# A change to a kernel

A Trainium2 kernel in Tile. Each change is traced through the code before it is run; then its result is given, and at the end why.

## The inputs

From the reference program:

~~~python
D_MODEL = 1024
BATCH = 1
SEQ = 256
DEPTH = 2
MIX_WIDTH = 2 * D_MODEL
HEAD_DIM = 128
HGRN_WIDTH = MIX_WIDTH // 2
NSA_WIDTH = MIX_WIDTH - HGRN_WIDTH
HGRN_HEADS = HGRN_WIDTH // HEAD_DIM
NSA_HEADS = NSA_WIDTH // HEAD_DIM
NSA_KV_GROUPS = 2
NSA_HEADS_PER_GROUP = NSA_HEADS // NSA_KV_GROUPS
KV_WIDTH = NSA_KV_GROUPS * HEAD_DIM
N_BRANCHES = 3
HGRN_CHUNK = 64
CMP_BLOCK = 32
CMP_STRIDE = 16
SEL_BLOCK = 64
N_SELECT = 16
WINDOW = 512
Q_BLOCK = 128
ROPE_THETA = 500000.0
ROT_DIM = HEAD_DIM // 4
NORM_EPS = 1e-6
FORCE_SCORE = 1e4
IN_SPLITS = (HGRN_WIDTH, HGRN_WIDTH, HGRN_WIDTH, HGRN_WIDTH,
             NSA_WIDTH, KV_WIDTH, KV_WIDTH, KV_WIDTH, KV_WIDTH, KV_WIDTH, KV_WIDTH,
             NSA_HEADS * N_BRANCHES, NSA_WIDTH)
IN_COLS = sum(IN_SPLITS)
kernel_name = "hgrn2_nsa_parallel_hybrid"
_drawn_inputs = setup_inputs
def setup_inputs(seed: int = 0) -> dict:
    key = jax.random.key(seed)
    k = jax.random.split(key, 16)
    def nrm(kk, shape, scale):
        return jax.random.normal(kk, shape, jnp.float32) * scale
    L, D = CMP_BLOCK, HEAD_DIM
    return {
        "x": nrm(k[0], (BATCH, SEQ, D_MODEL), 1.0),
        "pre_norm": 1.0 + nrm(k[1], (DEPTH, D_MODEL), 0.02),
        "post_norm": 1.0 + nrm(k[2], (DEPTH, D_MODEL), 0.02),
        "w_in": nrm(k[3], (DEPTH, D_MODEL, IN_COLS), D_MODEL ** -0.5),
        "hgrn_lb_logits": nrm(k[4], (DEPTH, HGRN_WIDTH), 0.5),
        "hgrn_out_norm": 1.0 + nrm(k[5], (DEPTH, HEAD_DIM), 0.02),
        "cmp_pos_k": nrm(k[6], (DEPTH, L, D), 0.1),
        "cmp_w1_k": nrm(k[7], (DEPTH, L * D, D), (L * D) ** -0.5),
        "cmp_b1_k": nrm(k[8], (DEPTH, D), 0.01),
        "cmp_w2_k": nrm(k[9], (DEPTH, D, D), D ** -0.5),
        "cmp_pos_v": nrm(k[10], (DEPTH, L, D), 0.1),
        "cmp_w1_v": nrm(k[11], (DEPTH, L * D, D), (L * D) ** -0.5),
        "cmp_b1_v": nrm(k[12], (DEPTH, D), 0.01),
        "cmp_w2_v": nrm(k[13], (DEPTH, D, D), D ** -0.5),
        "w_out": nrm(k[14], (DEPTH, MIX_WIDTH, D_MODEL), MIX_WIDTH ** -0.5),
    }
def setup_inputs(seed=0):
    import zlib
    import numpy as np
    out = dict(_drawn_inputs(seed))
    spreads = {}
    factors = {'cmp_pos_k': 8.0, 'cmp_b1_k': 64.0, 'cmp_b1_v': 8.0}
    for name, (base, spread) in spreads.items():
        noise = np.random.default_rng([zlib.crc32(name.encode()), seed]).standard_normal(out[name].shape)
        drawn = base * np.exp(spread * noise) if base else spread * noise
        out[name] = __import__('jax').numpy.asarray(drawn.astype(out[name].dtype))
    for name, factor in factors.items():
        out[name] = (out[name] * factor).astype(out[name].dtype)
    return out
~~~

## The kernel

This version passes the check below. Parts that the changes do not touch are left out, as marked.

~~~python
import heapq
import numpy as np
from contextlib import ExitStack
import concourse.bass as bass
import concourse.tile as tile
import concourse.bacc as bacc
from concourse import mybir
from concourse.bass_utils import run_bass_kernel_spmd
F32 = mybir.dt.float32
F32R = mybir.dt.float32r
U8 = mybir.dt.uint8
BF = mybir.dt.bfloat16
AF = mybir.ActivationFunctionType
OP = mybir.AluOpType
AX = mybir.AxisListType
D = 1024
T = 256
DEPTH = 2
HD = 128
NH = 8
G = 2
KT = D // 128
NT = T // 128
NCMP = 15
RH = 16
EPS = 1e-6
NEG = -1e30
C_HQ, C_HF, C_HI, C_HZ, C_NQ = 0, 1024, 2048, 3072, 4096
C_KC, C_KS, C_KW, C_NG, C_NZ = 5120, 5632, 6144, 6656, 6680
SCALE = HD ** -0.5
LEVELS = (1, 2, 4, 8, 16, 32)
CTW = 544
SAFE = 1e-35
UW = 1072
RING = 8
LAG = 6.0
CS = (0.0, 3.0)
CP = (2.0, 3.0)
# ... lines 39 to 41 left out
LQ = 4.0
LK = 8.0
LH = 10.0
PW = 7.0
PS = 48.0
def shape_tables():
    def rope(pos, scale):
        inv = np.float32(500000.0) ** (np.float32(-2.0) * np.arange(RH, dtype=np.float32) / np.float32(32))
        ang = pos.astype(np.float32)[:, None] * inv.astype(np.float32)[None, :]
        c = np.cos(ang.astype(np.float64)).astype(np.float32)
        s = np.sin(ang.astype(np.float64)).astype(np.float32)
        return np.concatenate([c, c, -s, s], axis=1) * np.float32(scale)
    t = np.arange(T)
    j = np.arange(128)
    parts = [np.eye(128, dtype=np.float32)]
    for scale in (SCALE, 1.0):
        r = rope(t, scale)
        parts.append(r[:128])
        parts.append(r[128:])
    e = 16 * np.arange(NCMP) + 31
    rc = np.zeros((128, 64), np.float32)
    rc[:NCMP] = rope(e, 1.0)
    parts.append(rc)
    for a in range(NT):
        cm = np.where(e[None, :] <= (a * 128 + j)[:, None], 0.0, NEG)
        parts.append(np.concatenate([cm, np.full((128, 1), NEG / 10)], axis=1).astype(np.float32))
    sel = np.zeros((128, 2, 30), np.float32)
    for part in range(2):
        for a in range(2):
            for g in range(G):
                for n in range(NCMP):
                    sel[34 * part + 16 * g + n + a, a, 15 * g + n] = 1.0
            sel[34 * part + 32 + a, a, :] = 1.0
    parts.append(sel.reshape(128, 60))
    f = np.concatenate(parts, axis=1).astype(np.float32)
    f = np.ascontiguousarray(np.pad(f, ((0, 0), (0, CTW - f.shape[1]))))
    causal = np.where(j[None, :] <= j[:, None], 0.0, NEG).astype(np.float32)
    block = ((j[:, None] // 64 == j[None, :] // 64) & (j[:, None] <= j[None, :])).astype(np.float32)
    f2 = np.ascontiguousarray(np.concatenate([causal, block], axis=1))
    ms = []
    for b in LEVELS:
        tt = np.concatenate([np.arange(x + b, x + 2 * b) for x in range(0, 128, 2 * b)])
        ms.append((j[:, None] // (2 * b) == tt[None, :] // (2 * b)) & (j[:, None] % (2 * b) < b))
    m = np.ascontiguousarray(np.concatenate(ms, axis=1).astype(np.float32))
    return f, f2, m
def build(ctx, tc, A, out):
    nc = tc.nc
    V, S, P = nc.vector, nc.scalar, nc.tensor
    cp = ctx.enter_context(tc.tile_pool(name="cp", bufs=1))
    wp = ctx.enter_context(tc.tile_pool(name="wp", bufs=1))
    sp = ctx.enter_context(tc.tile_pool(name="sp", bufs=2))
    pp = ctx.enter_context(tc.tile_pool(name="pp", bufs=1, space=bass.MemoryType.PSUM))
    def bank(tag, bufs):
        return pp.tile([128, 512], F32, name="ps_" + tag, tag=tag, bufs=bufs)
    def mmb():
        return bank("mm", 3)
    def sb_():
        return bank("s", 2)
    def tb():
        return bank("t", 2)
    def ob():
        return bank("o", 1)
    clock, heap, count = [0.0], [], [0]
    def later(lag, fn, ch):
        heapq.heappush(heap, (clock[0] + lag, count[0], ch, fn))
        count[0] += 1
    def tick(us):
        clock[0] += us
        while heap and heap[0][0] <= clock[0]:
            heapq.heappop(heap)[3]()
    def flush(*chs):
        while any(h[2] in chs for h in heap):
            due = min(h for h in heap if h[2] in chs)
            heap.remove(due)
            heapq.heapify(heap)
            due[3]()
    def quad(a, g, dt):
        return wp.tile([128, 4, 128], dt, name="q%d%d" % (a, g), tag="q%d%d" % (a, g), bufs=1)
    def slot(tag, dt=F32):
        return wp.tile([128, 1088 if tag in ("N0", "N1") else 1024], dt, name="s" + tag, tag=tag, bufs=1)
    def small(shape, nm, bufs=2):
        return sp.tile(shape, F32, name=nm, tag=nm, bufs=bufs)
    dp = ctx.enter_context(tc.tile_pool(name="dp", bufs=1, space=bass.MemoryType.DRAM))
    xs = dp.tile([T, D], F32, name="xs")
    def load_x(l, tiles=range(NT), parts=1):
        src = A["x"][0] if l == 0 else xs
        r = []
        n = D // parts
        for a in tiles:
            t = slot("B%d" % (2 + a))[:, :D]
            for q in range(parts):
                nc.sync.dma_start(out=t[:, q * n:(q + 1) * n], in_=src[a * 128:(a + 1) * 128, q * n:(q + 1) * n])
            r.append(t)
        return r
    def load_bc(tag, src, l):
        g = slot(tag)[:, :D]
        nc.sync.dma_start(out=g, in_=src[l:l + 1, :].to_broadcast([128, D]))
        return [g[:, 0:512], g[:, 512:1024]]
    def in_group(l, c0, n):
        w = A["w_in"][l].rearrange("(k p) n -> p k n", p=128)
        return [(w[:, 2 * u:2 * u + 2, c0:c0 + n], (2, n)) for u in range(KT // 2)]
    def in_pairs(l, c0):
        w = A["w_in"][l].rearrange("(k p) n -> p k n", p=128)
        return [(w[:, 4 * u:4 * u + 4, c0 + 256 * h:c0 + 256 * h + 256], (4, 256)) for h in range(2) for u in range(2)]
    def cmp_units(l, nm):
        w = A[nm][l].rearrange("(a r d) o -> d r a o", a=2, r=16)
        return [(w[:, 4 * u:4 * u + 4], (4, 2, 128)) for u in range(4)]
    def out_units(l):
        w = A["w_out"][l].rearrange("(k p) n -> p k n", p=128)
        return [(w[:, k, :], (D,)) for k in range(2 * KT)]
# ... lines 152 to 154 left out
        plan += in_pairs(l, C_HF) + in_pairs(l, C_HF + 512)
        plan += in_pairs(l, C_KC) + in_group(l, C_KW, 536) + cmp_units(l, "cmp_w1_k")
        plan += in_group(l, C_KS, 512) + cmp_units(l, "cmp_w1_v")
        plan += in_pairs(l, C_HQ) + in_pairs(l, C_HQ + 512)
        plan += in_group(l, C_HI, 512) + in_group(l, C_HI + 512, 512)
        plan += in_group(l, C_HZ, 512) + in_group(l, C_HZ + 512, 512)
        plan += in_pairs(l, C_NZ) + in_pairs(l, C_NZ + 512)
        plan += out_units(l)
    class Ring:
        def __init__(self):
            self.made, self.taken, self.used = [], 0, 0
            self.split, self.lag = [], 0.0
        def convert(self, n):
            while len(self.split) < n:
                raw, hi, lo, shaped = self.made[len(self.split)]
                S.copy(out=hi, in_=raw)
                V.tensor_tensor(out=lo, in0=raw, in1=hi.bitcast(F32), op=OP.subtract)
                self.split.append((shaped(hi), shaped(lo)))
        def fill(self, n=RING):
            while len(self.made) < min(len(plan), self.used + n):
                src, dims = plan[len(self.made)]
                w = int(np.prod(dims))
                self.convert(len(self.made) - 2)
                raw = wp.tile([128, UW], F32, name="raw", tag="raw", bufs=3)[:, :w]
                hi = wp.tile([128, UW], F32R, name="whi", tag="whi", bufs=RING)[:, :w]
                lo = wp.tile([128, UW], F32R, name="wlo", tag="wlo", bufs=RING)[:, :w]
                def shaped(t, dims=dims):
                    if len(dims) == 3:
                        return t.rearrange("p (a b c) -> p a b c", a=dims[0], b=dims[1])
                    if len(dims) == 2:
                        return t.rearrange("p (a b) -> p a b", a=dims[0])
                    return t
                if len(dims) == 3:
                    for a in range(dims[1]):
                        nc.sync.dma_start(out=shaped(raw)[:, :, a, :], in_=src[:, :, a, :])
                else:
                    nc.sync.dma_start(out=shaped(raw), in_=src)
                self.made.append((raw, hi, lo, shaped))
                if self.lag:
                    later(self.lag, lambda n=len(self.made): self.convert(n), "w")
                else:
                    self.convert(len(self.made))
        def take(self, n):
            self.convert(self.taken + n)
            r = self.split[self.taken:self.taken + n]
            assert len(r) == n
            self.taken += n
            return r
        def done(self, n):
            self.used += n
            self.fill()
    ct = cp.tile([128, CTW], F32, name="ct")
    ident = ct[:, 0:128]
    rope_q = [ct[:, 128 + 64 * a:192 + 64 * a] for a in range(NT)]
    rope_k = [ct[:, 256 + 64 * a:320 + 64 * a] for a in range(NT)]
    rope_c = ct[:, 384:448]
    cmask = [ct[:, 448 + 16 * a:464 + 16 * a] for a in range(NT)]
    sel = ct[:, 480:540].rearrange("p (a n) -> p a n", a=2)
    cm3 = cp.tile([128, 384], BF, name="cm3")
    posh = cp.tile([128, 128], F32R, name="posh")
    posl = cp.tile([128, 128], F32R, name="posl")
    colT = cp.tile([128, 32], F32, name="colT")
    lb = cp.tile([128, 2, NH], F32, name="lb")
    w2 = cp.tile([128, 2, 128], F32, name="w2")
    eps_t = cp.tile([128, 1], F32, name="eps_t")
    eps_w = cp.tile([128, 1], F32, name="eps_w")
    pat = cp.tile([128, 1024], U8, name="pat")
    mask64 = cp.tile([128, 128], U8, name="mask64")
    fl = cp.tile([128, DEPTH * 2], F32, name="fl")
    act3 = cp.tile([128, G, 96], F32, name="act3")
    pcs = cp.tile([128, 4, 96], F32, name="pcs")
    ATt = cp.tile([128, 2048], F32, name="ATt")
    AT = [ATt[:, 1024 * i:1024 * (i + 1)].rearrange("p (x t) -> p x t", x=8) for i in range(2)]
    kTh = cp.tile([128, G, 528], F32R, name="kTh")
    kTl = cp.tile([128, G, 528], F32R, name="kTl")
    def consts():
        nc.sync.dma_start(out=ct, in_=A["ct"])
    def consts2():
        rows = sp.tile([128, 128], F32, name="rows", tag="st", bufs=2)
        prow = sp.tile([128, 128], F32, name="prow", tag="st", bufs=2)
        m2 = sp.tile([128, 256], F32, name="m2", tag="st", bufs=2)
        nc.sync.dma_start(out=m2, in_=A["ct2"])
        nc.gpsimd.memset(cm3, 0.0)
        nc.gpsimd.memset(rows, 0.0)
        nc.gpsimd.memset(ATt, 0.0)
        nc.gpsimd.memset(act3, 0.0)
        nc.gpsimd.memset(pcs, 0.0)
        for t in (kTh, kTl):
            nc.gpsimd.memset(t[:, :, 271:272].bitcast(F32), 0.0)
        nc.gpsimd.memset(pat, 0.0)
        nc.gpsimd.memset(pat.rearrange("p (b t) -> p b t", t=32)[:, :, 0:1], 1.0)
        for i, nm in enumerate(("cmp_b1_k", "cmp_b1_v", "hgrn_out_norm")):
            nc.sync.dma_start(out=rows[2 * i:2 * i + 2, :], in_=A[nm])
        nc.sync.dma_start(out=rows[6:22, :], in_=A["hgrn_lb_logits"].rearrange("l (h p) -> (l h) p", p=128))
        for i, nm in enumerate(("cmp_pos_k", "cmp_pos_v")):
            nc.sync.dma_start(out=prow[64 * i:64 * i + 64, :], in_=A[nm].rearrange("l j d -> (l j) d"))
        ps = tb()
        P.transpose(out=ps[:, 0:128], in_=prow, identity=ident)
        P.transpose(out=ps[:, 128:256], in_=rows, identity=ident)
        V.tensor_copy(out=posh, in_=ps[:, 0:128])
        V.tensor_tensor(out=posl, in0=ps[:, 0:128], in1=posh.bitcast(F32), op=OP.subtract)
        V.tensor_copy(out=colT, in_=ps[:, 128:160])
        V.tensor_copy(out=mask64, in_=m2[:, 128:256])
        V.tensor_copy(out=cm3[:, 128:256], in_=m2[:, 0:128])
        lower_bound()
    def lower_bound():
# ... lines 261 to 264 left out
        V.tensor_tensor(out=m, in0=z0, in1=z1, op=OP.max)
        V.tensor_tensor(out=e[:, 0, :], in0=z0, in1=m, op=OP.subtract)
        V.tensor_tensor(out=e[:, 1, :], in0=z1, in1=m, op=OP.subtract)
        S.activation(out=e, in_=e, func=AF.Exp)
        V.tensor_tensor(out=s, in0=e[:, 0, :], in1=e[:, 1, :], op=OP.add)
        V.reciprocal(out=s, in_=s)
        V.tensor_tensor(out=e, in0=e, in1=s[:, None, :].to_broadcast([128, 2, NH]), op=OP.mult)
        V.tensor_tensor(out=s, in0=e[:, 0, :], in1=e[:, 1, :], op=OP.add)
        V.tensor_tensor(out=s, in0=s, in1=e[:, 0, :], op=OP.subtract)
        V.tensor_scalar(out=lb[:, 0, :], in0=s, scalar1=0.0, scalar2=None, op0=OP.max)
        V.tensor_scalar(out=lb[:, 1, :], in0=lb[:, 0, :], scalar1=-1.0, scalar2=1.0, op0=OP.mult, op1=OP.add)
    Hhi = cp.tile([128, NT, KT, 128], F32R, name="Hhi")
    Hlo = cp.tile([128, NT, KT, 128], F32R, name="Hlo")
    N = [None, None]
    qlo = cp.tile([128, NT, NH, 128], F32R, name="qlo")
    Qh, OT = {}, {}
    vhi = cp.tile([128, NT, 2, T], F32R, name="vhi")
    vlo = cp.tile([128, NT, 2, T], F32R, name="vlo")
    vcs = cp.tile([128, G, HD], F32R, name="vcs")
    gt = cp.tile([128, NT, NH, 3], F32, name="gt")
    def rstd_of(ss, n, width, nm):
        r = small([128, width], nm)
        S.activation(out=r, in_=ss, func=AF.Sqrt, bias=eps_t, scale=1.0 / n)
        V.reciprocal(out=r, in_=r)
        return r
    def norm_in(xa, a, gpre, tag, lag):
        h = slot(tag)[:, :D]
        ss = small([128, 2], "ss")
        for q in range(2):
            S.activation(out=h[:, q * 512:(q + 1) * 512], in_=xa[:, q * 512:(q + 1) * 512], func=AF.Square,
                         accum_out=ss[:, q:q + 1])
        V.tensor_tensor(out=ss[:, 0:1], in0=ss[:, 0:1], in1=ss[:, 1:2], op=OP.add)
        r = rstd_of(ss[:, 0:1], D, 1, "r1")
        for q in range(2):
            V.scalar_tensor_tensor(out=h[:, q * 512:(q + 1) * 512], in0=xa[:, q * 512:(q + 1) * 512], scalar=r,
                                   in1=gpre[q], op0=OP.mult, op1=OP.mult)
        def turn_h():
            for q in range(2):
                ps = tb()
                for k in range(4):
                    P.transpose(out=ps[:, k * 128:(k + 1) * 128],
                                in_=h[:, (4 * q + k) * 128:(4 * q + k + 1) * 128], identity=ident)
                hi = Hhi[:, a, 4 * q:4 * q + 4, :].rearrange("p k t -> p (k t)")
                lo = Hlo[:, a, 4 * q:4 * q + 4, :].rearrange("p k t -> p (k t)")
                S.copy(out=hi, in_=ps)
                V.tensor_tensor(out=lo, in0=ps, in1=hi.bitcast(F32), op=OP.subtract)
        if lag:
            later(lag, turn_h, "n")
        else:
            turn_h()
    def mm_a(ps, un, u, a, c, n):
        for i in range(2):
            k = 2 * u + i
            hh, hl = Hhi[:, a, k, :], Hlo[:, a, k, :]
            wh, wl = (t[:, i, c:c + n] for t in un)
            P.matmul(out=ps, lhsT=hh, rhs=wh, start=k == 0, stop=False)
            P.matmul(out=ps, lhsT=hh, rhs=wl, start=False, stop=False)
            P.matmul(out=ps, lhsT=hl, rhs=wh, start=False, stop=k == KT - 1)
        tick(6 * n / 2400.0)
    def mm_b(ps, un, u, c):
        for i in range(4):
            k = 4 * u + i
            hh, hl = Hhi[:, :, k, :], Hlo[:, :, k, :]
            wh, wl = (t[:, i, c:c + 128] for t in un)
            P.matmul(out=ps, lhsT=wh, rhs=hh, start=k == 0, stop=False)
            P.matmul(out=ps, lhsT=wh, rhs=hl, start=False, stop=False)
            P.matmul(out=ps, lhsT=wl, rhs=hh, start=False, stop=k == KT - 1)
            if i % 2:
                tick(6 * 256 / 2400.0)
    def rope(dst, src, tab, n, scale, rows=128):
        t = small([128, n, 32], "rt%d" % n)[:rows]
        S.activation(out=dst[:, :, 32:], in_=src[:, :, 32:], func=AF.Copy, scale=scale)
        c = tab[:rows, None, 0:32].to_broadcast([rows, n, 32])
        s0 = tab[:rows, None, 32:48].to_broadcast([rows, n, 16])
        s1 = tab[:rows, None, 48:64].to_broadcast([rows, n, 16])
        V.tensor_tensor(out=t, in0=src[:, :, 0:32], in1=c, op=OP.mult)
        V.tensor_tensor(out=dst[:, :, 0:16], in0=src[:, :, 16:32], in1=s0, op=OP.mult)
        V.tensor_tensor(out=dst[:, :, 16:32], in0=src[:, :, 0:16], in1=s1, op=OP.mult)
        V.tensor_tensor(out=dst[:, :, 0:32], in0=dst[:, :, 0:32], in1=t, op=OP.add)
    def a_pair(ring, evac, lag):
        units, ps = [], {}
        for n in range(8 + lag):
            for a, i in ((0, n), (1, n - lag)):
                if not 0 <= i < 8:
                    continue
                if a == 0:
                    units += ring.take(1)
                g, u = divmod(i, 4)
                if u == 0:
                    ps[a, g] = mmb()
                mm_a(ps[a, g], units[i], u, a, 0, 512)
                if a:
                    ring.done(1)
                if u == 3:
                    evac(a, g, ps[a, g])
    def b_group(ring, evac):
        for hp in range(2):
            un = ring.take(2)
            ps = mmb()
            for i in range(2):
                for u in range(2):
                    mm_b(ps[:, i * 256:(i + 1) * 256], un[u], u, i * 128)
                    if i:
                        ring.done(1)
            evac(hp, ps)
    def nq_evac(a, g, ps):
        st = sp.tile([128, 4, 128], F32, name="st", tag="st", bufs=2)
        rope(st, ps.rearrange("p (h d) -> p h d", h=4), rope_q[a], 4, SCALE)
        def turn_q():
            tp = tb()
            for h in range(4):
                P.transpose(out=tp[:, h * 128:(h + 1) * 128], in_=st[:, h, :], identity=ident)
            Qh[a, g] = quad(a, g, F32R)
            hi = Qh[a, g].rearrange("p h t -> p (h t)")
            lo = qlo[:, a, 4 * g:4 * g + 4, :].rearrange("p h t -> p (h t)")
            S.copy(out=hi, in_=tp)
            V.tensor_tensor(out=lo, in0=tp, in1=hi.bitcast(F32), op=OP.subtract)
        later(LQ, turn_q, "q")
    def nz(ring):
        for g in range(2):
            held = []
            def evac(hp, ps):
                held.append(ps)
                if hp == 0:
                    return
                flush("a%d" % g)
                for i in range(2):
                    z = small([128, 512], "st")
                    S.activation(out=z, in_=held[i], func=AF.Silu)
                    for a in range(NT):
                        ov = OT[a, g][:, 2 * i:2 * i + 2, :]
                        V.tensor_tensor(out=ov, in0=z.rearrange("p (h a t) -> p h a t", h=2, a=2)[:, :, a], in1=ov,
                                        op=OP.mult)
                if g:
                    S.activation(out=eps_w, in_=z[:, 0:1], func=AF.Sqrt, bias=eps_t, scale=0.0)
            b_group(ring, evac)
    def nsplit():
        for a in range(NT):
            for g in range(2):
                zv = OT[a, g]
                hi, lo = Hhi[:, a, 4 * g:4 * g + 4, :], Hlo[:, a, 4 * g:4 * g + 4, :]
                S.copy(out=hi, in_=zv)
                V.tensor_tensor(out=lo, in0=zv, in1=hi.bitcast(F32), op=OP.subtract)
    def kcvc(l, ring):
        kcs = []
        def evac(i, ps):
            KC = slot("N%d" % i, F32R).rearrange("p (r c) -> p r c", c=68)
            src = ps.rearrange("p (g m r) -> p g m r", g=2, r=16)
            hi = KC[:, :, 0:32].rearrange("p r (g m) -> p g m r", g=2)
            lo = KC[:, :, 34:66].rearrange("p r (g m) -> p g m r", g=2)
            for g in range(G):
                S.copy(out=hi[:, g], in_=src[:, g])
                V.tensor_tensor(out=lo[:, g], in0=src[:, g], in1=hi[:, g].bitcast(F32), op=OP.subtract)
            for c0, p_ in ((32, posh), (66, posl)):
                pv = p_[:, (2 * i + l) * 32:(2 * i + l + 1) * 32].rearrange("p (a r) -> p r a", a=2)
                V.tensor_copy(out=KC[:, :, c0:c0 + 2], in_=pv.bitcast(F32))
            kcs.append(KC)
        b_group(ring, evac)
        return kcs
    def compress(l, i, ring, KC):
        un = ring.take(4)
        yp = sb_()
        for r in range(16):
            wh, wl = (t[:, r % 4].rearrange("p a o -> p (a o)") for t in un[r // 4])
            P.matmul(out=yp[0:68, 0:256], lhsT=KC[:, r, :], rhs=wh, start=r == 0, stop=False)
            P.matmul(out=yp[0:68, 0:256], lhsT=KC[:, r, :], rhs=wl, start=False, stop=r == 15)
            if r % 4 == 3:
                ring.done(1)
            tick(2 * 256 / 2400.0)
        ys = small([128, 256], "st")
        act = small([128, 30], "ca")
        S.copy(out=ys[0:68], in_=yp[0:68, 0:256])
        def sums():
            y1 = tb()
            for a in range(2):
                P.matmul(out=y1[:, 0:30], lhsT=ys[0:68, a * 128:(a + 1) * 128], rhs=sel[0:68, a, :],
                         start=a == 0, stop=a == 1)
            S.activation(out=act, in_=y1[:, 0:30], func=AF.Silu, bias=colT[:, 2 * i + l:2 * i + l + 1])
            if i:
                S.activation(out=eps_w, in_=act[:, 0:1], func=AF.Exp, scale=0.0)
                a3 = act3.rearrange("p g (c n) -> p g c n", c=3)
                S.copy(out=a3[:, :, :, 0:NCMP], in_=act.rearrange("p (g n) -> p g n", g=2)[:, :, None, :]
                       .to_broadcast([128, 2, 3, NCMP]))
            later(L2[i], second, "c")
        def second():
            y2 = tb()
            n = 96 if i else NCMP
            for g in range(G):
                lhs = act3[:, g, :] if i else act[:, g * 15:(g + 1) * 15]
                P.matmul(out=y2[0:n, g * 128:(g + 1) * 128], lhsT=lhs, rhs=w2[:, i, :], start=True, stop=True)
            y2v = y2[0:n, 0:256].rearrange("p (g d) -> p g d", g=2)
            if i:
                S.copy(out=vcs[0:96], in_=y2v)
                V.tensor_tensor(out=vcs[32:64], in0=y2v[32:64], in1=vcs[32:64].bitcast(F32), op=OP.subtract)
                return
            kst = sp.tile([128, 2, 128], F32, name="kst", tag="st", bufs=2)
            rope(kst[0:NCMP], y2v, rope_c, 2, 1.0, NCMP)
            def third():
                tp = tb()
                for g in range(G):
                    P.transpose(out=tp[:, g * 128:g * 128 + NCMP], in_=kst[0:NCMP, g, :],
                                identity=ident[0:NCMP, 0:NCMP])
                split_k(256, NCMP, tp.rearrange("p (g n) -> p g n", g=4)[:, 0:2, 0:NCMP])
            later(L3, third, "c")
        later(L1[i], sums, "c")
    def split_k(o, n, src):
        S.copy(out=kTh[:, :, o:o + n], in_=src)
        V.tensor_tensor(out=kTl[:, :, o:o + n], in0=src, in1=kTh[:, :, o:o + n].bitcast(F32), op=OP.subtract)
    KOFF = ((128, 0), (272, 400))
    def keys(a, br, ps):
        kst = sp.tile([128, 2, 128], F32, name="kst", tag="st", bufs=2)
        rope(kst, ps.rearrange("p (g d) -> p g d", g=2), rope_k[a], 2, 1.0)
        def turn_k():
            tp = tb()
            for g in range(G):
                P.transpose(out=tp[:, g * 128:(g + 1) * 128], in_=kst[:, g, :], identity=ident)
            o = KOFF[br][a]
            split_k(o, 128, tp[:, 0:256].rearrange("p (g t) -> p g t", g=2))
        later(LK, turn_k, "k")
    def vals(a, br, ps):
        hi, lo = vhi[:, a, br, :], vlo[:, a, br, :]
        S.copy(out=hi, in_=ps)
        V.tensor_tensor(out=lo, in0=ps, in1=hi.bitcast(F32), op=OP.subtract)
    def kv_s(ring):
        un = ring.take(4)
        for a in range(NT):
            ps = mmb()
            for u in range(4):
                mm_a(ps, un[u], u, a, 0, 512)
                if a:
                    ring.done(1)
            keys(a, 0, ps[:, 0:256])
            vals(a, 0, ps[:, 256:512])
    def kv_w(ring):
        un = ring.take(4)
# ... lines 500 to 511 left out
    def attend(a, g):
# ... lines 513 to 526 left out
            def qk(out, k0, k1):
                P.matmul(out=out, lhsT=qh, rhs=kTh[:, g, k0:k1], start=True, stop=False)
                P.matmul(out=out, lhsT=qh, rhs=kTl[:, g, k0:k1], start=False, stop=False)
                P.matmul(out=out, lhsT=ql, rhs=kTh[:, g, k0:k1], start=False, stop=True)
# ... lines 531 to 550 left out
        def cmp_exp():
            m = small([128, 4], "cm")
            V.tensor_reduce(out=m, in_=pc, axis=AX.X, op=OP.max)
            V.tensor_tensor(out=pc, in0=pc, in1=m[:, :, None].to_broadcast([128, 4, 16]), op=OP.subtract)
            S.activation(out=pc, in_=pc, func=AF.Exp)
# ... lines 556 to 569 left out
        def turn_c():
            box["pcT"] = sp.tile([128, 512], F32R, name="pcT", tag="st", bufs=2)
            tp = tb()
            for h in range(4):
                P.transpose(out=tp[0:96, h * 128:(h + 1) * 128], in_=pcs[:, h, :], identity=ident)
            S.copy(out=box["pcT"][0:96], in_=tp[0:96])
        def turn_p(turn, hp, k):
            PT = slot("%s%d" % ("NB"[g], turn % 2), F32R)[:, 0:1024].rearrange("p (x y) -> p x y", x=2)
            kp = nk - 1 - k
            tp = tb()
            for b in range(2):
                c = (kp if b == 0 else k) * 128
                for i in range(2):
                    P.transpose(out=tp[:, (b * 2 + i) * 128:(b * 2 + i + 1) * 128],
                                in_=Pm[2 * hp + i][:, b, c:c + 128], identity=ident)
            S.copy(out=PT[:, 0, :], in_=tp)
            V.tensor_tensor(out=PT[:, 1, :], in0=tp, in1=PT[:, 0, :].bitcast(F32), op=OP.subtract)
            PTs[hp, k] = PT
        def values(hp, k):
# ... lines 589 to 592 left out
            PT = PTs.pop((hp, k))
# ... lines 594 to 608 left out
        for n, st in enumerate(steps):
# ... lines 610 to 613 left out
    def attention(wait, span):
# ... lines 615 to 627 left out
        step = span / sum(w for w, ch, f in seq)
        for w, ch, f in seq:
            later(wait, f, ch)
            wait += w * step
    HT = (("A0", "A1", "A2", "A3"), ("B0", "B1", "B2", "B3"))
    def hgrn_fk(l, c, ring, F, K, scaled):
        def evac(hp, ps):
            s = slice(hp * 512, hp * 512 + 512)
            S.activation(out=F[:, s], in_=ps, func=AF.Sigmoid)
            S.activation(out=K[:, s], in_=ps, func=AF.Sigmoid, scale=-1.0)
            if l > 0:
                for i in range(2):
                    h = 4 * c + 2 * hp + i
                    s1 = slice(hp * 512 + i * 256, hp * 512 + (i + 1) * 256)
                    S.activation(out=F[:, s1], in_=F[:, s1], func=AF.Identity, scale=lb[:, 1, h:h + 1],
                                 bias=lb[:, 0, h:h + 1])
                    if scaled:
                        V.tensor_scalar(out=K[:, s1], in0=K[:, s1], scalar1=lb[:, 1, h:h + 1], scalar2=None,
                                        op0=OP.mult)
        b_group(ring, evac)
    def hgrn_fast(l, c, ring):
        F, C, K, Q = (slot(t)[:, 0:1024] for t in HT[c])
# ... lines 650 to 673 left out
        def forward():
            V.tensor_copy(out=fs.rearrange("p u x y -> p (u x y)"), in_=Fb[:, :, 0])
            V.memset(Fb[:, :, 0:1], 0.0)
            V.tensor_tensor_scan(out=C, data0=F, data1=pat, initial=0.0, op0=OP.mult, op1=OP.add)
# ... lines 678 to 697 left out
        def backward():
            V.tensor_tensor_scan(out=Q[:, 0:1023][:, ::-1], data0=F[:, 1:1024][:, ::-1],
                                 data1=K1[:, 1:1024][:, ::-1], initial=kf[:, 31:32], op0=OP.mult, op1=OP.add)
        def scale():
            V.tensor_tensor(out=K, in0=K, in1=Q, op=OP.mult)
        def refs():
            V.tensor_copy(out=base[:, :, :, 0], in_=fs[:, :, :, 0])
            V.tensor_tensor(out=base[:, :, :, 1], in0=fs[:, :, :, 0], in1=gc[:, 0], op=OP.mult)
            V.tensor_tensor(out=p64, in0=base[:, :, :, 1], in1=ce[:, :, :, 1], op=OP.mult)
            V.tensor_copy(out=mx[:, :, 0, :], in_=b4[:, :, 1, 0, :])
            V.tensor_tensor(out=mx[:, :, 1, :], in0=b4[:, :, 1, 1, :],
                            in1=p4[:, :, 1, 0:1].to_broadcast([128, 4, 2]), op=OP.mult)
            V.tensor_tensor(out=kx[:, :, 0], in0=c4[:, :, 0, 0, 1], in1=p4[:, :, 0, 1], op=OP.mult)
            V.tensor_copy(out=kx[:, :, 1], in_=c4[:, :, 0, 1, 1])
        def lower_keys():
            K4 = K.rearrange("p (h a x t) -> p h a x t", h=4, a=2, x=2)
            V.tensor_tensor(out=k64.rearrange("p (u t) -> p u t", u=8),
                            in0=K.rearrange("p (u x t) -> p u x t", u=8, x=2)[:, :, 0, :],
                            in1=ce[:, :, 0, 1:2].to_broadcast([128, 8, 64]), op=OP.mult)
            V.tensor_tensor(out=kxt.rearrange("p (h x t) -> p h x t", h=4, x=2), in0=K4[:, :, 0],
                            in1=kx[:, :, :, None].to_broadcast([128, 4, 2, 64]), op=OP.mult)
# ... lines 719 to 722 left out
            def q_evac(hp, ps):
                s = slice(hp * 512, hp * 512 + 512)
                V.tensor_tensor(out=Q[:, s], in0=ps, in1=C[:, s], op=OP.mult)
# ... lines 726 to 737 left out
            def block(hp):
                ps = sb_()
                for i in range(4):
                    b = 4 * hp + i
                    P.matmul(out=ps[:, i * 128:(i + 1) * 128], lhsT=K[:, b * 128:(b + 1) * 128],
                             rhs=Q[:, b * 128:(b + 1) * 128], start=True, stop=True)
                V.copy_predicated(out=AT[c][:, 4 * hp:4 * hp + 4, :],
                                  mask=mask64[:, None, :].to_broadcast([128, 4, 128]),
                                  data=ps.rearrange("p (i t) -> p i t", i=4))
            def level64():
                ps = sb_()
                for b in range(8):
                    P.matmul(out=ps[0:64, b * 64:(b + 1) * 64], lhsT=k64[:, b * 64:(b + 1) * 64],
                             rhs=q64[:, b * 64:(b + 1) * 64], start=True, stop=True)
                S.copy(out=AT[c][0:64, :, 64:128], in_=ps[0:64].rearrange("p (u t) -> p u t", u=8))
# ... lines 753 to 755 left out
    AXs = [None]
    def cross(kt, qt, st, c):
        ps = sb_()
        for i in range(4):
            P.matmul(out=ps[:, i * 128:(i + 1) * 128], lhsT=kt[:, i * st:i * st + 128],
                     rhs=qt[:, i * st:i * st + 128], start=True, stop=True)
        if c == 0:
            AXs[0] = slot("A3")
        S.copy(out=AXs[0][:, c * 512:(c + 1) * 512], in_=ps)
# ... lines 765 to 768 left out
            def q_evac(hp, ps):
                s = slice(hp * 512, hp * 512 + 512)
                S.copy(out=qd[:, s], in_=ps)
                V.tensor_tensor(out=QP[:, s], in0=ps, in1=Pf[:, s], op=OP.mult)
# ... lines 773 to 808 left out
    def hgrn_o(l, vi):
        ax = AXs[0].rearrange("p (c i t) -> p c i t", c=2, i=4)
        ss = small([128, NT, 8], "hss")
        sq = slot("A2")
        def mix(a, c):
# ... lines 814 to 823 left out
            for i in range(4):
                S.activation(out=sq[:, i * 128:(i + 1) * 128], in_=ov[:, i, :], func=AF.Square,
                             accum_out=ss[:, a, 4 * c + i:4 * c + i + 1])
        def norm():
            r = small([128, NT, 8], "hr")
            S.activation(out=r, in_=ss, func=AF.Sqrt, bias=eps_t, scale=1.0 / HD)
            V.reciprocal(out=r, in_=r)
            rs[0] = r
        rs = [None]
        for n, (a, c) in enumerate(((0, 0), (0, 1), (1, 0), (1, 1))):
            later(3.0 + 1.5 * n, lambda a=a, c=c: mix(a, c), "o")
        later(9.5, norm, "o")
        return rs
    def hi(ring):
        flush("h0", "h1")
        vi = [slot("A0"), slot("A1")]
        def evac(a, g, ps):
            S.copy(out=vi[a][:, g * 512:(g + 1) * 512], in_=ps)
        a_pair(ring, evac, 3)
        return vi
    def hz(l, ring, rs):
        held = {}
        def evac(a, c, ps):
            held[a, c] = ps
            if c == 0:
                return
            flush("o", "a0")
            N[a] = [slot("N%d" % (2 * a + i), F32R)[:, 0:1024].rearrange("p (k t) -> p k t", k=NH) for i in range(2)]
            zg = slot("A2")
            for c in range(2):
                S.activation(out=zg[:, c * 512:(c + 1) * 512], in_=held[a, c], func=AF.Silu)
            for c in range(2):
                og = sp.tile([128, 4, 128], F32, name="og", tag="st", bufs=2)
                for i in range(4):
                    V.scalar_tensor_tensor(out=og[:, i, :], in0=AT[c][:, 2 * i + a, :],
                                           scalar=rs[0][:, a, 4 * c + i:4 * c + i + 1],
                                           in1=zg[:, (4 * c + i) * 128:(4 * c + i + 1) * 128],
                                           op0=OP.mult, op1=OP.mult)
                later(2.5 + 1.5 * c, lambda c=c, og=og: turn_o(a, c, og), "u")
        def turn_o(a, c, og):
            tp = tb()
            for i in range(4):
                P.transpose(out=tp[:, i * 128:(i + 1) * 128], in_=og[:, i, :], identity=ident)
            hi_, lo_ = (t[:, 4 * c:4 * c + 4, :].rearrange("p k t -> p (k t)") for t in N[a])
            gn = colT[:, 4 + l:5 + l]
            S.activation(out=hi_, in_=tp, func=AF.Copy, scale=gn)
            V.scalar_tensor_tensor(out=lo_, in0=tp, scalar=gn, in1=hi_.bitcast(F32), op0=OP.mult, op1=OP.subtract)
        a_pair(ring, evac, 8)
    def mm_o(ps, hi, lo, un, c, first, last):
        wh, wl = (t[:, c * 512:(c + 1) * 512] for t in un)
        P.matmul(out=ps, lhsT=hi, rhs=wh, start=first, stop=False)
        P.matmul(out=ps, lhsT=hi, rhs=wl, start=False, stop=False)
        P.matmul(out=ps, lhsT=lo, rhs=wh, start=False, stop=last)
        tick(3 * 512 / 2400.0)
    def finish(l, a, y, xa, gpost, gpre):
        yn = slot("A%d" % (2 * a))[:, :D]
        sq = small([128, 512], "st")
        ss = small([128, 2], "yss")
        for c in range(2):
            s = slice(c * 512, (c + 1) * 512)
            S.activation(out=sq, in_=y[c], func=AF.Square, accum_out=ss[:, c:c + 1])
            V.tensor_tensor(out=yn[:, s], in0=y[c], in1=gpost[c], op=OP.mult)
        V.tensor_tensor(out=ss[:, 0:1], in0=ss[:, 0:1], in1=ss[:, 1:2], op=OP.add)
        r = rstd_of(ss[:, 0:1], D, 1, "r1")
        for c in range(2):
            s = slice(c * 512, (c + 1) * 512)
            V.scalar_tensor_tensor(out=xa[:, s], in0=yn[:, s], scalar=r, in1=xa[:, s], op0=OP.mult, op1=OP.add)
            dst = out[0] if l == DEPTH - 1 else xs
            nc.sync.dma_start(out=dst[a * 128:(a + 1) * 128, s], in_=xa[:, s])
        if l < DEPTH - 1:
            norm_in(xa, a, gpre, "A%d" % (2 * a + 1), 8.0 if a == 0 else 0)
    def out_proj(l, ring):
        xr = load_x(l)
        gpost = load_bc("B1", A["post_norm"], l)
        gpre = load_bc("B0", A["pre_norm"], l + 1) if l + 1 < DEPTH else None
        y = [[mmb(), mmb()], [mmb(), ob()]]
        for k in range(8):
            un = ring.take(1)[0]
            for a in range(NT):
                for c in range(2):
                    mm_o(y[a][c], N[a][0][:, k, :], N[a][1][:, k, :], un, c, k == 0, False)
            ring.done(1)
        un = ring.take(8)
        for a in range(NT):
            if a == 0 or l == DEPTH - 1:
                order = [(k, c) for c in range(2) for k in range(8)]
            else:
                order = [(k, c) for k in range(8) for c in range(2)]
            for k, c in order:
                mm_o(y[a][c], Hhi[:, a, k, :], Hlo[:, a, k, :], un[k], c, False, k == 7)
                if a == 1 and c == 1:
                    ring.done(1)
            finish(l, a, y[a], xr[a], gpost, gpre)
    def layers(general):
        ring = Ring()
        lm = None
        if not general:
            V.memset(eps_t, EPS)
            S.activation(out=eps_w, in_=eps_t, func=AF.Sqrt)
        grow = slot("B0")[0:1, :D]
        ones = slot("B4")[0:1, 0:128]
        V.memset(ones, 1.0)
        nc.sync.dma_start(out=grow, in_=A["pre_norm"][0:1, :])
        xr = load_x(0, (0,), 2)
        gpre = [mmb(), mmb()]
        for q in range(2):
            P.matmul(out=gpre[q], lhsT=ones, rhs=grow[:, q * 512:(q + 1) * 512], start=True, stop=True)
        if general:
            lf = slot("B1")[:, 0:384]
            lm = pat[:, 0:384]
            nc.sync.dma_start(out=lf, in_=A["lm"])
            V.tensor_copy(out=lm, in_=lf)
        else:
            consts()
        ring.fill(2)
        norm_in(xr[0], 0, gpre, "A1", 0)
        xr += load_x(0, (1,), 1)
        ring.fill(4)
        norm_in(xr[1], 1, gpre, "A3", 0)
        ring.fill()
        ring.lag = LAG
        if not general:
            consts2()
        for l in range(DEPTH):
            a_pair(ring, nq_evac, 8 if l else 4)
            rests = []
            for c in range(2):
                if general:
                    rests.append(hgrn_general(l, c, ring, lm))
                else:
                    if l and c == 0:
                        nc.gpsimd.memset(ATt, 0.0)
                    rests.append(hgrn_fast(l, c, ring))
            for i, nm in enumerate(("cmp_w2_k", "cmp_w2_v")):
                nc.sync.dma_start(out=w2[:, i, :], in_=A[nm][l])
            kcs = kcvc(l, ring)
            kv_w(ring)
            compress(l, 0, ring, kcs[0])
            kv_s(ring)
            compress(l, 1, ring, kcs[1])
            flush("q")
            attention(PW, PS)
            for c in range(2):
                rests[c]()
            vi = hi(ring)
            rs = hgrn_o(l, vi)
            hz(l, ring, rs)
            nz(ring)
            flush("a0", "a1", "o", "u")
            if l == DEPTH - 1 and not general:
                decide()
            nsplit()
            out_proj(l, ring)
            flush("n")
    fi = cp.tile([1, 1], mybir.dt.int32, name="fi")
    def decide():
        fm = small([128, 1], "fm", 1)
        f1 = small([1, 1], "f1", 1)
        V.tensor_reduce(out=fm, in_=fl, axis=AX.X, op=OP.min)
        ps = tb()
        P.transpose(out=ps[0:1, 0:128], in_=fm, identity=ident)
        V.tensor_reduce(out=f1, in_=ps[0:1, 0:128], axis=AX.X, op=OP.min)
        V.tensor_scalar(out=fi, in0=f1, scalar1=SAFE, scalar2=None, op0=OP.is_lt)
    layers(False)
    v = nc.values_load(fi[0:1, 0:1], min_val=0, max_val=1,
                       skip_runtime_bounds_check_because="a comparison gives 0 or 1")
    with tc.If(v > 0):
        layers(True)
_INS = ["x", "pre_norm", "post_norm", "w_in", "hgrn_lb_logits", "hgrn_out_norm", "cmp_pos_k", "cmp_w1_k", "cmp_b1_k",
        "cmp_w2_k", "cmp_pos_v", "cmp_w1_v", "cmp_b1_v", "cmp_w2_v", "w_out"]
def kernel(**inputs):
    nc = bacc.Bacc("TRN2", target_bir_lowering=False, num_devices=1)
    arrays = {n: np.ascontiguousarray(inputs[n]) for n in _INS}
    arrays["ct"], arrays["ct2"], arrays["lm"] = shape_tables()
    A = {n: nc.dram_tensor("in_" + n, a.shape, mybir.dt.from_np(a.dtype), kind="ExternalInput").ap()
         for n, a in arrays.items()}
    out = nc.dram_tensor("out_x", (1, T, D), F32, kind="ExternalOutput").ap()
    with tile.TileContext(nc) as tc, ExitStack() as ctx:
        build(ctx, tc, A, out)
    r = run_bass_kernel_spmd(nc, [{"in_" + n: a for n, a in arrays.items()}], core_ids=[0])
    return r.results[0]["out_x"]
~~~

## The check

Each version is built for the chip and then run in the instruction-level simulator with its race detector on. The run must end, and the outputs must be finite and agree with the reference within bounds. A version can fail by a data race, a semaphore race, a deadlock, NaN or inf, wrong values, a read of memory that it has not written, or a refusal by the build. The simulator fills memory that was never written with NaN and refuses most reads of bytes that still belong to an earlier tile. Tile gives a tile its slot at its first write; tiles of one tag take their slots in the order in which the code first writes them, while other ready work may be reordered; a deadlock over slots is found when the kernel is built.

## Change 1, to the kernel above

~~~diff
--- before.py
+++ after.py
@@ -167,8 +167,12 @@
         def convert(self, n):
             while len(self.split) < n:
                 raw, hi, lo, shaped = self.made[len(self.split)]
-                S.copy(out=hi, in_=raw)
-                V.tensor_tensor(out=lo, in0=raw, in1=hi.bitcast(F32), op=OP.subtract)
+                w = raw.shape[-1]
+                step = w if self.split else w // 2
+                for c in range(0, w, step):
+                    S.copy(out=hi[:, c:c + step], in_=raw[:, c:c + step])
+                    V.tensor_tensor(out=lo[:, c:c + step], in0=raw[:, c:c + step],
+                                    in1=hi[:, c:c + step].bitcast(F32), op=OP.subtract)
                 self.split.append((shaped(hi), shaped(lo)))
         def fill(self, n=RING):
             while len(self.made) < min(len(plan), self.used + n):
@@ -187,6 +191,9 @@
                 if len(dims) == 3:
                     for a in range(dims[1]):
                         nc.sync.dma_start(out=shaped(raw)[:, :, a, :], in_=src[:, :, a, :])
+                elif not self.made:
+                    for i in range(dims[0]):
+                        nc.sync.dma_start(out=shaped(raw)[:, i, :], in_=src[:, i, :])
                 else:
                     nc.sync.dma_start(out=shaped(raw), in_=src)
                 self.made.append((raw, hi, lo, shaped))
@@ -228,13 +235,12 @@
     kTh = cp.tile([128, G, 528], F32R, name="kTh")
     kTl = cp.tile([128, G, 528], F32R, name="kTl")
     def consts():
-        nc.sync.dma_start(out=ct, in_=A["ct"])
+        nc.sync.dma_start(out=ct[:, 128:], in_=A["ct"][:, 128:])
     def consts2():
-        rows = sp.tile([128, 128], F32, name="rows", tag="st", bufs=2)
-        prow = sp.tile([128, 128], F32, name="prow", tag="st", bufs=2)
-        m2 = sp.tile([128, 256], F32, name="m2", tag="st", bufs=2)
+        rows = small([128, 128], "rows", 1)
+        prow = small([128, 128], "prow", 1)
+        m2 = small([128, 256], "m2", 1)
         nc.sync.dma_start(out=m2, in_=A["ct2"])
-        nc.gpsimd.memset(cm3, 0.0)
         nc.gpsimd.memset(rows, 0.0)
         nc.gpsimd.memset(ATt, 0.0)
         nc.gpsimd.memset(act3, 0.0)
@@ -312,10 +318,10 @@
             later(lag, turn_h, "n")
         else:
             turn_h()
-    def mm_a(ps, un, u, a, c, n):
+    def mm_a(ps, un, u, a, c, n, H=None):
         for i in range(2):
             k = 2 * u + i
-            hh, hl = Hhi[:, a, k, :], Hlo[:, a, k, :]
+            hh, hl = (t[:, k, :] for t in (H[a] if H else (Hhi[:, a], Hlo[:, a])))
             wh, wl = (t[:, i, c:c + n] for t in un)
             P.matmul(out=ps, lhsT=hh, rhs=wh, start=k == 0, stop=False)
             P.matmul(out=ps, lhsT=hh, rhs=wl, start=False, stop=False)
@@ -341,7 +347,7 @@
         V.tensor_tensor(out=dst[:, :, 0:16], in0=src[:, :, 16:32], in1=s0, op=OP.mult)
         V.tensor_tensor(out=dst[:, :, 16:32], in0=src[:, :, 0:16], in1=s1, op=OP.mult)
         V.tensor_tensor(out=dst[:, :, 0:32], in0=dst[:, :, 0:32], in1=t, op=OP.add)
-    def a_pair(ring, evac, lag):
+    def a_pair(ring, evac, lag, H=None):
         units, ps = [], {}
         for n in range(8 + lag):
             for a, i in ((0, n), (1, n - lag)):
@@ -352,7 +358,7 @@
                 g, u = divmod(i, 4)
                 if u == 0:
                     ps[a, g] = mmb()
-                mm_a(ps[a, g], units[i], u, a, 0, 512)
+                mm_a(ps[a, g], units[i], u, a, 0, 512, H)
                 if a:
                     ring.done(1)
                 if u == 3:
@@ -367,9 +373,9 @@
                     if i:
                         ring.done(1)
             evac(hp, ps)
-    def nq_evac(a, g, ps):
+    def nq_evac(a, g, ps, tab=None, scale=SCALE):
         st = sp.tile([128, 4, 128], F32, name="st", tag="st", bufs=2)
-        rope(st, ps.rearrange("p (h d) -> p h d", h=4), rope_q[a], 4, SCALE)
+        rope(st, ps.rearrange("p (h d) -> p h d", h=4), rope_q[a] if tab is None else tab, 4, scale)
         def turn_q():
             tp = tb()
             for h in range(4):
@@ -914,38 +920,93 @@
                 if a == 1 and c == 1:
                     ring.done(1)
             finish(l, a, y[a], xr[a], gpost, gpre)
+    def first(ring, general):
+        grow = slot("B0")[0:8, 0:128]
+        if not general:
+            V.memset(cm3, 0.0)
+            V.memset(eps_t, EPS)
+            S.activation(out=eps_w, in_=eps_t, func=AF.Sqrt)
+            nc.sync.dma_start(out=ident, in_=A["ct"][:, 0:128])
+        nc.sync.dma_start(out=grow, in_=A["pre_norm"][0].rearrange("(k p) -> k p", p=128))
+        xr = load_x(0, (0,), 2)
+        if not general:
+            wps = ob()
+            for i in range(9):
+                P.matmul(out=wps[:, 0:384], lhsT=cm3[:, 0:128], rhs=cm3, start=True, stop=True)
+        gcol = small([128, 8], "gcol", 1)
+        gp = sb_()
+        P.transpose(out=gp[:, 0:8], in_=grow, identity=ident[0:8, 0:8])
+        V.tensor_copy(out=gcol, in_=gp[:, 0:8])
+        full = [slot("N%d" % a)[:, 0:1024].rearrange("p (k t) -> p k t", k=8) for a in range(NT)]
+        H = [[slot("A%d" % (2 * a + i), F32R).rearrange("p (k t) -> p k t", k=8) for i in range(2)] for a in range(NT)]
+        def turn_x(a):
+            for q in range(2):
+                ps = tb()
+                for k in range(4):
+                    P.transpose(out=ps[:, k * 128:(k + 1) * 128],
+                                in_=xr[a][:, (4 * q + k) * 128:(4 * q + k + 1) * 128], identity=ident)
+                ks = slice(4 * q, 4 * q + 4)
+                V.tensor_tensor(out=full[a][:, ks, :], in0=ps.rearrange("p (k t) -> p k t", k=4),
+                                in1=gcol[:, ks, None].to_broadcast([128, 4, 128]), op=OP.mult)
+                S.copy(out=H[a][0][:, ks, :], in_=full[a][:, ks, :])
+                V.tensor_tensor(out=H[a][1][:, ks, :], in0=full[a][:, ks, :], in1=H[a][0][:, ks, :].bitcast(F32),
+                                op=OP.subtract)
+        tabs, scales = [], []
+        def stats(a):
+            ss = small([128, 2], "ss")
+            for q in range(2):
+                sq = small([128, 512], "sq0")
+                S.activation(out=sq, in_=xr[a][:, q * 512:(q + 1) * 512], func=AF.Square, accum_out=ss[:, q:q + 1])
+            V.tensor_tensor(out=ss[:, 0:1], in0=ss[:, 0:1], in1=ss[:, 1:2], op=OP.add)
+            r = rstd_of(ss[:, 0:1], D, 1, "r1")
+            sc = small([128, 1], "rsc")
+            tab = small([128, 64], "rtab")
+            V.tensor_scalar(out=sc, in0=r, scalar1=SCALE, scalar2=None, op0=OP.mult)
+            V.tensor_scalar(out=tab, in0=rope_q[a], scalar1=r, scalar2=None, op0=OP.mult)
+            tabs.append(tab)
+            scales.append(sc)
+            rd = small([128, 128], "rd")
+            V.tensor_scalar(out=rd, in0=ident, scalar1=r, scalar2=None, op0=OP.mult)
+            def spread():
+                rb = tb()
+                P.matmul(out=rb[:, 0:128], lhsT=ones, rhs=rd, start=True, stop=True)
+                V.tensor_tensor(out=full[a], in0=full[a], in1=rb[:, None, 0:128].to_broadcast([128, 8, 128]),
+                                op=OP.mult)
+                S.copy(out=Hhi[:, a], in_=full[a])
+                V.tensor_tensor(out=Hlo[:, a], in0=full[a], in1=Hhi[:, a].bitcast(F32), op=OP.subtract)
+            later(8.0, spread, "n")
+        ring.fill(1)
+        turn_x(0)
+        ring.fill(2)
+        xr += load_x(0, (1,), 1)
+        ring.fill(3)
+        if not general:
+            consts()
+        turn_x(1)
+        ring.fill(4)
+        ones = slot("B4")[:, 0:128]
+        V.memset(ones, 1.0)
+        stats(0)
+        ring.fill()
+        ring.lag = LAG
+        later(4.0, lambda: stats(1), "n")
+        if not general:
+            later(5.0, consts2, "n")
+        a_pair(ring, lambda a, g, ps: nq_evac(a, g, ps, tabs[a], scales[a]), 4, H)
+        flush("n")
     def layers(general):
         ring = Ring()
         lm = None
-        if not general:
-            V.memset(eps_t, EPS)
-            S.activation(out=eps_w, in_=eps_t, func=AF.Sqrt)
-        grow = slot("B0")[0:1, :D]
-        ones = slot("B4")[0:1, 0:128]
-        V.memset(ones, 1.0)
-        nc.sync.dma_start(out=grow, in_=A["pre_norm"][0:1, :])
-        xr = load_x(0, (0,), 2)
-        gpre = [mmb(), mmb()]
-        for q in range(2):
-            P.matmul(out=gpre[q], lhsT=ones, rhs=grow[:, q * 512:(q + 1) * 512], start=True, stop=True)
         if general:
             lf = slot("B1")[:, 0:384]
             lm = pat[:, 0:384]
             nc.sync.dma_start(out=lf, in_=A["lm"])
             V.tensor_copy(out=lm, in_=lf)
-        else:
-            consts()
-        ring.fill(2)
-        norm_in(xr[0], 0, gpre, "A1", 0)
-        xr += load_x(0, (1,), 1)
-        ring.fill(4)
-        norm_in(xr[1], 1, gpre, "A3", 0)
-        ring.fill()
-        ring.lag = LAG
-        if not general:
-            consts2()
         for l in range(DEPTH):
-            a_pair(ring, nq_evac, 8 if l else 4)
+            if l == 0:
+                first(ring, general)
+            else:
+                a_pair(ring, nq_evac, 8)
             rests = []
             for c in range(2):
                 if general:
@@ -992,7 +1053,7 @@
 _INS = ["x", "pre_norm", "post_norm", "w_in", "hgrn_lb_logits", "hgrn_out_norm", "cmp_pos_k", "cmp_w1_k", "cmp_b1_k",
         "cmp_w2_k", "cmp_pos_v", "cmp_w1_v", "cmp_b1_v", "cmp_w2_v", "w_out"]
 def kernel(**inputs):
-    nc = bacc.Bacc("TRN2", target_bir_lowering=False, num_devices=1)
+    nc = bacc.Bacc("TRN2", target_bir_lowering=False, num_devices=1, dynamic_dma_scratch_size=2048)
     arrays = {n: np.ascontiguousarray(inputs[n]) for n in _INS}
     arrays["ct"], arrays["ct2"], arrays["lm"] = shape_tables()
     A = {n: nc.dram_tensor("in_" + n, a.shape, mybir.dt.from_np(a.dtype), kind="ExternalInput").ap()
~~~

### Trace

1. Hunks in order.
 - `convert`: the first unit is split in two column halves; tags raw, whi, wlo.
 - `fill`: the first unit is loaded by `dims[0]` DMAs.
 - `consts`: loads only `ct[:, 128:]`.
 - `consts2`: rows, prow and m2 move from tag st to own one-buffer tags; the `cm3` memset leaves.
 - `mm_a`, `a_pair`: optional `H` as stationary source.
 - `nq_evac`: optional table and scale.
 - New `first`: tags B0, B2, B3, B4, N0, N1, A0 to A3, new small tags gcol, sq0, rsc, rtab, rd; PSUM tags o, s, t.
 - `layers`: prologue replaced by `first` at `l == 0`.
 - `kernel`: `dynamic_dma_scratch_size=2048`.

2. `convert`. The first unit comes from one of left-out lines 152 to 154; the a_pair consumer indexes `t[:, i, c:c + n]` for i in 0, 1 and n = 512, so dims are (2, 512) and w = 1024. `self.split` is empty, so step = 512 and c takes 0 and 512: all 1024 columns are written in hi and lo. From the second unit on, step = w and the loop runs once, for w = 1024 or 1072. No column is missed.

3. First-unit DMAs. `shaped(raw)[:, i, :]` is [128, 512] and `src[:, i, :]` is [128, 512], for i = 0, 1. Both halves of raw are loaded before the copies that read them; Tile orders these by tile dependence.

4. Is any part of `ct` read before it is written? `ident` is columns 0 to 127, loaded in `first` before the `grow` transpose. `consts()` loads 128 to 543 and comes before `stats(0)`, the first reader of `rope_q`. The two ranges meet at 128 without a gap. In the general pass both stay from the first pass.

5. `cm3`: the memset is now `V.memset(cm3, 0.0)` in `first`, before the nine warm-up matmuls read it, and `consts2` later writes columns 128 to 255. Operands are lhsT [128,128] bf16 and rhs [128,384] bf16, the output 384 fp32 in one bank. wps is never read, which only means its slot is freed after the last matmul; the next `ob()` user waits for that on TensorE.

6. `grow`: `pre_norm[0]` as [8, 128] lands in partitions 0 to 7. The transpose with `ident[0:8, 0:8]` gives `gp[p, k] = g[128k + p]` over all 128 partitions, so gcol is fully written. In `turn_x`, chunk k of x transposed carries feature 128k + p in partition p, and `gcol[:, ks, None]` broadcasts over the 128 tokens. That matches. VectorE takes one PSUM and one SBUF tensor there, within the PSUM page's limit of one PSUM tensor input.

7. Is the missing rstd put back? H holds x·g without r. The q product has tokens on partitions, so r is a per-partition factor. `rope` scales columns 32 and up by `sc = r * SCALE` through an activation Copy with a [128,1] scale, and the rotated 32 by `tab = rope_q * r`, where rope_q already contains SCALE. Both parts get r·SCALE exactly once.

8. `spread`: out[i, t] = sum over p of ones[p, i]·rd[p, t] with rd = diag(r), hence r[t] in every partition. `full` times this is x·g·r transposed, then split into Hhi and Hlo as before. The in-place multiply follows both H reads of `full` in trace order, so the write waits for them.

9. Does `tabs[1]` exist when asked for? The clock starts at 0, each mm_a ticks 6·512/2400 = 1.28. `stats(1)` is due at 4.0 and `consts2` at 5.0; the fourth tick reaches 5.12 and runs both, inside mm_a, before `evac(0, 0)`. `evac(1, 0)` comes only at n = 7. The list order is 0 then 1, since `stats(0)` ran directly. In the general pass the clock is not zero but differences are equal: `clock[0] + lag`.

10. Spread times: spread(0) due at 8.0 runs at 8.96, spread(1) due at 13.12 runs at 14.08; sixteen mm_a calls end at 20.48. `flush("n")` covers anything left. Only then does `hgrn_fast` call `b_group`, which reads Hhi and Hlo through `mm_b`. So no stale Hhi read, and pat, lb, colT from `consts2` are written by then too.

11. Slot reuse. N0 and N1 hold `full`; the next writer is `kcvc`, after both spreads in code order. A0 to A3 hold H until the last mm_a; the HGRN slots of HT are first written after. B2, B3 are read by turn_x and stats; B4's ones is read last by spread(1). Could a later first write precede these readers? All readers are issued before `first` returns, so the writers only wait on work already ahead. No cycle appears.

12. Deadlock over the ring: `fill(1)`, 2, 3, 4, then 8 run with lag 0, so each unit is converted at once and raw's three buffers are recycled without needing TensorE. whi and wlo have 8 buffers and only 8 units exist until the first `done`, at n = 4. The `consts2` DMAs queue behind these and need no ring slot held by a waiting reader. Its `tb()` waits for the prow and rows loads only.

13. PSUM rotation: mm has three banks; a_pair with lag 4 opens (0,0), then (0,1) and (1,0) at n = 4, then (1,1) at n = 8 after both evacuations of `(0,0)` and `(1,0)`. The t tiles of turn_x, consts2, spread and turn_q are each read promptly after writing, in code order.

14. Space. Added: rows 512, prow 512, m2 1024, gcol 32, sq0 4096, rsc 8, rtab 512, rd 1024, together 7720 bytes per partition. Small-tile padding could add a few hundred bytes. The scratch falls from 16384 to 2048 bytes, freeing 14336, provided the argument means what its name says. That scratch is the SWDGE descriptor carveout (SBUF page); every printed DMA is issued from `nc.sync`, which is HWDGE and has no SBUF ring. Whether left-out lines issue a GpSimd DMA is not visible.

15. General pass: eps_t, ident, cm3 persist in cp tiles; `lm` is written in pat as before; `first` skips only constants. `ones`, gcol and H are rewritten there.

16. Weighing: no printed fault remains. The riskiest new access is `tabs[a]` together with the deferred Hhi writes; the 5.12 tick before the first evac and `flush("n")` at the end of `first` close them. A lesser risk is the scratch argument. The forecast is a pass.

Verdict before the run: it passes the check (chance of passing: 86 in 100).

### Result

The version passed the check. It also gave the right result on a Trainium2 chip.

## Why change 1 passed

A near version deadlocked:

~~~text
DeadlockException: Deadlock detected!
Tile m2_269 (needed by I-270, InstDMACopy from kernel.py::243) is waiting for a slot of tag 'st' of pool 'sp' (bufs=2); all of that tag's slots are held by st_201, st_265.
Tile ps_mm_414 (needed by I-415, InstMatmult from kernel.py::326) is waiting for a slot of tag 'mm' of pool 'pp' (bufs=3); all of that tag's slots are held by ps_mm_227, ps_mm_314, ps_mm_321.
Tile whi_424 (needed by I-473, InstTensorCopy from kernel.py::173) is waiting for a slot of tag 'whi' (without tag= or offset=, a tile's tag is its name) of pool 'wp' (bufs=8); all of that tag's slots are held by whi_204, whi_210, whi_216, whi_222, whi_329, whi_358, whi_374, whi_404.
[cut]
~~~

From that version to this one:

~~~diff
--- before.py
+++ after.py
@@ -238,7 +238,7 @@
         nc.sync.dma_start(out=ct[:, 128:], in_=A["ct"][:, 128:])
     def consts2():
-        rows = sp.tile([128, 128], F32, name="rows", tag="st", bufs=2)
-        prow = sp.tile([128, 128], F32, name="prow", tag="st", bufs=2)
-        m2 = sp.tile([128, 256], F32, name="m2", tag="st", bufs=2)
+        rows = small([128, 128], "rows", 1)
+        prow = small([128, 128], "prow", 1)
+        m2 = small([128, 256], "m2", 1)
         nc.sync.dma_start(out=m2, in_=A["ct2"])
         nc.gpsimd.memset(rows, 0.0)
@@ -956,5 +956,5 @@
             ss = small([128, 2], "ss")
             for q in range(2):
-                sq = small([128, 512], "st")
+                sq = small([128, 512], "sq0")
                 S.activation(out=sq, in_=xr[a][:, q * 512:(q + 1) * 512], func=AF.Square, accum_out=ss[:, q:q + 1])
             V.tensor_tensor(out=ss[:, 0:1], in0=ss[:, 0:1], in1=ss[:, 1:2], op=OP.add)
@@ -966,5 +966,5 @@
             tabs.append(tab)
             scales.append(sc)
-            rd = small([128, 128], "st")
+            rd = small([128, 128], "rd")
             V.tensor_scalar(out=rd, in0=ident, scalar1=r, scalar2=None, op0=OP.mult)
             def spread():
~~~

The change could most easily have broken on slots. `consts2` now runs from `later(5.0, consts2, "n")`, inside the first `a_pair`, while `rd` tiles from `stats` are still waiting for `spread`.

In the near version `rd = small([128, 128], "st")` and consts2's rows, prow and m2 shared tag st, with two buffers. The message shows m2_269 waiting and both slots held by st_201 and st_265. These are likely the `rd` tiles of stats(0), made just before the last `ring.fill()`, and of stats(1), made just before consts2.

An `rd` is released only by the matmul into `rb = tb()` in `spread`. That code comes after consts2's `ps = tb()`. By the rule given with the check, tiles of one tag are first written in code order, so rb cannot be written before ps. The first write of ps is the transpose of prow, and prow waits behind m2 in tag st. That closes a cycle; the mm and whi waits likely follow from it.

The passing lines are `small([128, 128], "rd")` and `small([128, 256], "m2", 1)` with its two neighbours: neither side now waits for st. Which one would suffice alone was not run. In the earlier kernel consts2 used st too, but ran before `a_pair`, with no printed long-lived st tile.

The trace in hindsight. The forecast was right. The tag move was listed in step 1, but no step asked who held st across consts2; steps 11 and 12 found no cycle without naming `rd` and `ps`/`rb` in tag t. Step 12 is false: "Its `tb()` waits for the prow and rows loads only"; the first transposes also need a free t bank, and rows also waits for `nc.gpsimd.memset(rows, 0.0)`. Step 15 is false: "`first` skips only constants"; it also skips the nine warm-up matmuls. The tick times (5.12, 8.96, 14.08, 20.48) and the 7720 bytes recount. The pass settles the scratch argument's doubt for this build and for the chip run.

To carry over. When a setup routine is deferred into a loop, list the tiles that stay live across it, and check that none holds a slot of a tag it needs while its release waits on a later first write in another shared tag.
